# A change to a kernel

A Trainium2 kernel in raw Bass. Each change is traced through the code before it is run; then its result is given, and at the end why.

## The inputs

From the reference program:

~~~python
D_MODEL = 1024
BATCH = 1
SEQ = 2048
DEPTH = 1
DN_HEADS = 4
DN_HEAD_DIM = 128
DN_WIDTH = DN_HEADS * DN_HEAD_DIM
DN_CONV = 5
DN_CHUNK = 64
N_DIR = 2
SWA_Q_HEADS = 8
SWA_KV_HEADS = 2
SWA_HEAD_DIM = 64
SWA_WIDTH = SWA_Q_HEADS * SWA_HEAD_DIM
SWA_KV_WIDTH = SWA_KV_HEADS * SWA_HEAD_DIM
WINDOW = 128
BLOCK = 128
ROPE_THETA = 10000.0
EPS = 1e-6
MIX_WIDTH = DN_WIDTH + SWA_WIDTH
SPLITS = (DN_WIDTH, DN_WIDTH, DN_WIDTH, DN_WIDTH, N_DIR * DN_HEADS, N_DIR * DN_HEADS,
          SWA_WIDTH, SWA_KV_WIDTH, SWA_KV_WIDTH, SWA_WIDTH)
IN_WIDTH = 4 * DN_WIDTH + 2 * N_DIR * DN_HEADS + 2 * SWA_WIDTH + 2 * SWA_KV_WIDTH
CHUNK = 64
N_LEFT_CHUNKS = 8
BAND = (N_LEFT_CHUNKS + 1) * CHUNK
ATT_HEADS = 8
ATT_HEAD_DIM = 64
D_ATT = ATT_HEADS * ATT_HEAD_DIM
D_CONV = D_MODEL // 2
CONV_WIDTH = 3
MAX_REL = 128
N_REL = 2 * MAX_REL + 1
NEG_BIG = -1e30
IN_SIZES = (D_ATT, D_ATT, D_ATT, D_ATT, D_CONV, D_CONV, D_CONV, D_CONV, D_MODEL, D_MODEL)
IN_COLS = sum(IN_SIZES)
def setup_inputs(seed=0):
    out = dict(first_inputs(seed))
    for name, value in second_inputs(seed + 1).items():
        if name != "x":
            out[name + "_2"] = value
    return out
def setup_inputs(seed=0):
    import zlib
    import numpy as np
    out = dict(_drawn_inputs(seed))
    spreads = {}
    factors = {'norm_w': 3.812,
     'dn_out_norm_w': 19.309,
     'swa_q_norm_w': 8.0,
     'swa_k_norm_w': 8.0,
     'swa_sinks': 8.0,
     'rel_bias_2': 64.0,
     'conv_b_2': 64.0,
     'norm_g_2': 8.0,
     'w_att_out_2': 5.694}
    for name, (base, spread) in spreads.items():
        noise = np.random.default_rng([zlib.crc32(name.encode()), seed]).standard_normal(out[name].shape)
        drawn = base * np.exp(spread * noise) if base else spread * noise
        out[name] = __import__('jax').numpy.asarray(drawn.astype(out[name].dtype))
    for name, factor in factors.items():
        out[name] = (out[name] * factor).astype(out[name].dtype)
    return out
~~~

## The kernel

This version passes the check below. Parts that the changes do not touch are left out, as marked.

~~~python
from contextlib import ExitStack
import numpy as np
import concourse.bass as bass
from concourse import mybir
F32 = mybir.dt.float32
F32R = mybir.dt.float32r
I32 = mybir.dt.int32
ALU = mybir.AluOpType
ACT = mybir.ActivationFunctionType
AX_X = mybir.AxisListType.X
P = 128
SEQ = 2048
# ... lines 13 to 16 left out
NCOL = 512
GROUPS = SEQ // NCOL
# ... lines 19 to 29 left out
HD = 64
# ... lines 31 to 33 left out
LEVELS = (1, 2, 4, 8, 16, 32, 64)
HUGE = 3e38
START = 1
# ... lines 37 to 53 left out
    def sb(self, name, shape, dt=F32):
        return self.stack.enter_context(self.nc.sbuf_tensor(f"{self.name}_{name}", shape, dt))
# ... lines 56 to 62 left out
    def sems(self, name, n):
        return [self.sem(f"{name}{i}") for i in range(n)]
# ... lines 65 to 69 left out
        mm = nc.tensor.matmul(out, al, bh, start=False, stop=(last and i == n - 1))
# ... lines 71 to 89 left out
        mm = split_products(nc, out[:, at], [(whi[:, k, :], wlo[:, k, :], hi[:, k, at], lo[:, k, at])
                                             for k in range(KT)])
    return mm
def norm_project(nc, x, norm_row, consts, w_tiles, conv_w, hi, lo, out):
# ... lines 94 to 96 left out
    with Ctx(nc, "np", USED) as c:
        S = range(2)
        raw, whi, wlo = weight_tiles(c)
        wrow = c.sb("wrow", [P, DM])
        ident = c.sb("ident", [P, P])
# ... lines 102 to 117 left out
        turned = c.sems("turned", 2)
# ... lines 119 to 137 left out
        cols = [slice(g * NCOL, (g + 1) * NCOL) for g in range(GROUPS)]
# ... lines 139 to 145 left out
        def _(sp):
            def load_x(t):
                if t >= 4:
                    sp.wait_ge(turned[t % 2], t // 2 - 1 + START)
# ... lines 150 to 157 left out
            sp.dma_start(wrow[:], norm_row.to_broadcast([P, DM])).then_inc(norm_in, 16)
            sp.dma_start(ident[:], consts[:, C_ID * P:(C_ID + 1) * P]).then_inc(const_in, 16)
# ... lines 160 to 181 left out
        def _(act):
# ... lines 183 to 189 left out
            def round_rows(p):
                for e, t, s, at in rows_of(p):
                    act.wait_ge(turned[e], p + 1 + START)
# ... lines 193 to 225 left out
            for g in range(GROUPS + 1):
                if g < GROUPS:
                    act.wait_ge(piece_product[g], 1 + START)
                    nc.scalar.copy(pre[s][:, PAD + g * NCOL:PAD + (g + 1) * NCOL],
                                   pp[s][:, cols[g]]).then_inc(piece_copied[g], 1)
# ... lines 231 to 294 left out
        def _(pe):
            def turn(p):
                for e, t, s, at in rows_of(p):
                    pe.wait_ge(xs_ready[s], t // 4 + 1 + START)
                    pe.wait_ge(h_lo[e], p + START)
                    for k in range(KT):
                        part = slice(k * P, (k + 1) * P)
                        mm = nc.tensor.transpose(pt[e][:, part], xb[s][:, part], ident[:])
                    mm.then_inc(turned[e], 1)
# ... lines 304 to 336 left out
def rows_prepare(nc, w_groups, hi, lo, rows, consts, qkv, pack):
# ... lines 338 to 342 left out
    with Ctx(nc, "rp", USED) as c:
        S = range(2)
# ... lines 345 to 348 left out
        ident = c.sb("ident", [P, P])
# ... lines 350 to 390 left out
        def _(sp):
# ... lines 392 to 414 left out
            def store_rows(u):
# ... lines 416 to 418 left out
                sp.dma_start(rows[t, :, g * WR:(g + 1) * WR], ob[s][:]).then_inc(rows_stored[s], 16)
            load_fm(0)
            sp.dma_start(ident[:], consts[:, C_ID * P:(C_ID + 1) * P]).then_inc(const_in, 16)
# ... lines 422 to 550 left out
        def _(dve):
# ... lines 552 to 556 left out
            def front(v):
# ... lines 558 to 570 left out
                for dst, frm in ((out[s][:, 1, :], 2), (q_tok[:], 0)):
                    ins = nc.vector.tensor_tensor(dst.rearrange("p (h t) -> p h t", h=2), qk_p[s][:, frm:frm + 2, :],
                                                  norm[:, 2, frm:frm + 2].unsqueeze(2).to_broadcast([P, 2, P]), ALU.mult)
                ins.then_inc(normed[s], 1)
# ... lines 575 to 580 left out
            for v in range(HALVES):
# ... lines 582 to 589 left out
                for d in S:
                    ins = nc.vector.tensor_tensor(out[s][:, 5 * (1 - d), :].rearrange("p (h t) -> p h t", h=2),
                                                  kq_p[:, 0:2, :],
                                                  tri[:, d, :].unsqueeze(1).to_broadcast([P, 2, P]), ALU.mult)
                ins.then_inc(kq_masked, 1)
GA, GB = 2, 4
G_CUM, G_NBETA = range(GA)
G_BETA, G_EREST, G_NBETAE, G_ETOT = range(GB)
def gate_rows_decays(nc, w_group, hi, lo, out, consts, rows, dt_bias, a_log, gates):
    WIDTH = 512
    N = TILES * GATES
    with Ctx(nc, "pg", USED) as c:
# ... lines 602 to 651 left out
        def _(sp):
# ... lines 653 to 657 left out
            sp.dma_start(logits[:], rows[:, :, BETA_AT:BETA_AT + 2 * GATES].rearrange("t p c -> p t c")).then_inc(
# ... lines 659 to 662 left out
            sp.dma_start(bias[:], dt_bias.to_broadcast([P, GATES])).then_inc(loaded, 16)
            sp.dma_start(alog[:], a_log.to_broadcast([P, GATES])).then_inc(loaded, 16)
# ... lines 665 to 675 left out
        def _(act):
# ... lines 677 to 696 left out
            for d in range(2):
                at = slice(4 * d, 4 * d + 4)
# ... lines 699 to 706 left out
        def _(dve):
# ... lines 708 to 713 left out
            nc.vector.tensor_tensor(x[:], logits[:, :, GATES:2 * GATES], bias[:].unsqueeze(1).to_broadcast(bc),
# ... lines 715 to 727 left out
            nc.vector.tensor_tensor(g[:], x[:], rate[:].unsqueeze(1).to_broadcast(bc), ALU.mult).then_inc(rated, 1)
# ... lines 729 to 737 left out
            for d in range(2):
                at = slice(4 * d, 4 * d + 4)
                nc.vector.tensor_copy(pk[:, d, :, GA + G_BETA, :], beta[:, :, at]).then_inc(dve_packed, 1)
                nc.vector.tensor_scalar(pk[:, d, :, G_NBETA, :], beta[:, :, at], -1.0, None, ALU.mult).then_inc(
# ... lines 742 to 745 left out
        def _(pe):
            for t in range(TILES):
                s = t % 2
                at = slice(t * P, (t + 1) * P)
                if t == 4:
                    pe.wait_ge(decay_ready, 1 + START)
                    for d in range(2):
                        four = slice(4 * d, 4 * d + 4)
# ... lines 754 to 763 left out
def delta_scan(nc, consts, z_masks, t1_masks, pack, gates, o):
    W = DN_W
    NL = len(LEVELS) - 2
    HP = P // 2
    QP = P // 4
    D = range(2)
    B = range(2)
    at_half = [slice(g * HP, (g + 1) * HP) for g in B]
    cols = [slice(h * P, (h + 1) * P) for h in range(4)]
    with Ctx(nc, "ds", USED) as c:
        ident = c.sb("ident", [P, P])
        idc = c.sb("idc", [P, HP])
        zmask = c.sb("zmask", [P, 2 * NL, QP], I32)
        tmask = c.sb("tmask", [P, 2, QP], I32)
        kk = [c.sb(f"kk{d}", [P, W]) for d in D]
        ga = [c.sb(f"ga{d}", [P, GA, 4]) for d in D]
        pk = [[c.sb(f"pk{d}{b}", [P, 2, 5, W // 2]) for b in B] for d in D]
        gb = [[c.sb(f"gb{d}{b}", [P, GB, 4]) for b in B] for d in D]
        dec = [c.sb(f"dec{d}", [P, 4, P]) for d in D]
        erow = [[c.sb(f"erow{d}{b}", [P, W]) for b in B] for d in D]
        neg_m = [[c.sb(f"neg_m{d}{b}", [P, 4, P]) for b in B] for d in D]
        a_t = [[c.sb(f"a_t{d}{b}", [P, 4, P]) for b in B] for d in D]
        kdec = [[c.sb(f"kdec{d}{b}", [P, 4, P]) for b in B] for d in D]
# ... lines 787 to 793 stand in the diff
        uf = [c.sb(f"uf{d}", [P, 4, P]) for d in D]
        vd = [c.sb(f"vd{d}", [P, 4, P]) for d in D]
        vnew = [c.sb(f"vnew{d}", [P, 4, P]) for d in D]
        ob = [c.sb(f"ob{d}", [P, W]) for d in D]
        state = [c.sb(f"state{d}", [P, 4, P]) for d in D]
        ps = [c.ps(f"ps{d}", [P, 4, W]) for d in D]
        const_in = c.sem("const_in")
        preset = c.sem("preset")
        early_in = c.sems("early_in", 2)
        pack_in = [c.sems(f"pack_in{d}", 2) for d in D]
        row_done = c.sems("row_done", 2)
# ... lines 805 to 817 stand in the diff
        yx_copied = c.sems("yx_copied", 2)
        x_done = c.sems("x_done", 2)
        x_copied = c.sems("x_copied", 2)
        uf_copied = c.sems("uf_copied", 2)
# ... lines 822 to 837 left out
        def heads(ap):
            return ap.rearrange("p (h t) -> p h t", h=4)
# ... lines 840 to 843 left out
        def gate(ap):
            return ap.rearrange("p (c e) -> p c e", c=2).unsqueeze(3).to_broadcast([P, 2, 2, P])
        def half(ap, b, odd):
            return ap.rearrange("p h (a two b) -> p h a two b", two=2, b=b)[:, :, :, odd, :]
# ... lines 848 to 855 left out
        def _(sp):
            def load_early(i, d):
                sp.dma_start(kk[d][:].rearrange("p (c w) -> p c w", c=2), pack[tile_of(d, i), :, :, 6, :].rearrange(
                    "c p w -> p c w")).then_inc(early_in[d], 16)
                sp.dma_start(ga[d][:], gates[d, tile_of(d, i), :, 0:4 * GA].rearrange(
# ... lines 861 to 866 left out
            def step(j, b, more):
                i = 2 * j + b
                if more > 2:
                    for d in D:
                        sp.wait_ge(m_done[d], i + 3 + START)
                        load_early(i + 3, d)
                for d in D:
                    sp.wait_ge(o_copied[d], i + 1 + START)
                    sp.dma_start(o[d, tile_of(d, i)], ob[d][:]).then_inc(stored[d], 16)
                    if more > 1:
                        sp.wait_ge(state_done[d], i + 1 + START)
                        load_pack(i + 2, b, d)
            sp.dma_start(ident[:], consts[:, C_ID * P:(C_ID + 1) * P]).then_inc(const_in, 16)
            for d in D:
                load_early(0, d)
            for g in B:
                sp.dma_start(idc[at_half[g], :], consts[at_half[g], C_ID * P + g * HP:C_ID * P + (g + 1) * HP]).then_inc(
# ... lines 884 to 888 left out
            for d in D:
                sp.wait_ge(m_done[d], 1 + START)
# ... lines 891 to 893 left out
            for d in D:
                sp.wait_ge(m_done[d], 2 + START)
# ... lines 896 to 900 left out
        def _(pool):
# ... lines 902 to 909 left out
            def gate_q(i, b, d):
                pool.wait_ge(erow_done[d], i + 1 + START)
                nc.gpsimd.tensor_tensor(pairs(qg[d][b][:]), packed_heads(d, b, "q_fm"), pairs(heads(erow[d][b][:])),
                                        ALU.mult).then_inc(gated[d], 1)
            def intra(i, u, b, d):
# ... lines 915 to 917 left out
                nc.gpsimd.tensor_tensor(pairs(a_t[d][b][:]), packed_heads(d, b, "kq"), pairs(dec[d][:]),
                                        ALU.mult).then_inc(a_ready[d], 1)
            def step(j, b, more):
                i = 2 * j + b
                if more:
# ... lines 923 to 930 left out
            for d in D:
                pool.wait_ge(pack_in[d][0], 32 + START)
                pool.wait_ge(decay_done[d], 1 + START)
                nc.gpsimd.tensor_tensor(pairs(a_t[d][0][:]), packed_heads(d, 0, "kq"), pairs(dec[d][:]),
# ... lines 935 to 939 left out
            for d in D:
                gate_k(0, 0, d)
            steps(step)
        @block.vector
# ... lines 944 to 954 stand in the diff
                    rows = at_half[g]
                    ins = nc.vector.copy_predicated(half(t1[d][rows], 1, d)[:, :, :, 0],
# ... lines 957 to 972 stand in the diff
                    "p (h t) -> p h t", h=4)).then_inc(yx_copied[d], 1)
            def state_term(i, b, d):
                dve.wait_ge(ks_done[d], i + 1 + START)
                dve.wait_ge(v_gated[d], i + 1 + START)
                dve.wait_ge(vnew_done[d], i + START)
                for h in range(4):
                    ins = nc.vector.scalar_tensor_tensor(
                        out=vd[d][:, h, :], in0=ps[d][:, 2, cols[h]], scalar=gb[d][b][:, G_NBETAE, h:h + 1],
                        in1=vb[d][:, h, :], op0=ALU.mult, op1=ALU.add)
                ins.then_inc(vd_done[d], 1)
            def next_state(i, b, d):
                dve.wait_ge(kv_done[d], i + 1 + START)
                for h in range(4):
                    ins = nc.vector.scalar_tensor_tensor(out=state[d][:, h, :], in0=state[d][:, h, :],
                                                         scalar=gb[d][b][:, G_ETOT, h:h + 1],
                                                         in1=ps[d][:, 2, cols[h]], op0=ALU.mult, op1=ALU.add)
                ins.then_inc(state_done[d], 1)
            def step(j, b, more):
                i = 2 * j + b
# ... lines 992 to 997 stand in the diff
                            state_term(i, b, d)
                    if more > 1 and n == 3:
                        lower(i + 2, b, 0)
# ... lines 1001 to 1013 stand in the diff
            for d in D:
                nc.vector.memset(state[d][:], 0.0).then_inc(preset, 1)
                nc.vector.memset(uf[d][:], 0.0).then_inc(preset, 1)
                nc.vector.tensor_copy(t1[d][:], id4).then_inc(preset, 1)
                for n in range(NL):
                    nc.vector.tensor_copy(packed(z[d][:, n].rearrange("p h t -> p (h t)"), LEVELS[n + 1]),
                                          half(id4, LEVELS[n + 1], 1 - d)).then_inc(preset, 1)
            dve.wait_ge(preset, 2 * (3 + NL) + START)
            for d in D:
# ... lines 1023 to 1037 stand in the diff
            def differences(i, d, pair):
                act.wait_ge(row_done[d], i + 1 + START)
                if pair == 0:
                    act.wait_ge(m_done[d], i + START)
                    act.wait_ge(a_ready[d], i + START)
                for h in (2 * pair, 2 * pair + 1):
                    ins = nc.scalar.activation(dec[d][:, h, :], ps[d][:, 3, cols[h]], ACT.Abs, scale=-1.0,
                                               bias=ga[d][:, G_CUM, h:h + 1])
                if pair:
                    ins.then_inc(diff_done[d], 1)
            def decays(i, d):
                act.wait_ge(diff_done[d], i + 1 + START)
# ... lines 1050 to 1071 stand in the diff
                nc.scalar.copy(uf[d][at_half[d], :, at_half[1 - d]], ps[d][at_half[d], 0, 4 * HP:8 * HP].rearrange(
                    "p (h t) -> p h t", h=4)).then_inc(x_copied[d], 1)
            def copy_vnew(i, d):
                act.wait_ge(vnew_done[d], i + 1 + START)
                act.wait_ge(o_done[d], i + START)
                nc.scalar.copy(vnew[d][:], heads(ps[d][:, 2, :])).then_inc(vnew_copied[d], 1)
            def copy_o(i, d):
                act.wait_ge(o_done[d], i + 1 + START)
                act.wait_ge(stored[d], 16 * i + START)
                nc.scalar.copy(ob[d][:], ps[d][:, 3, :]).then_inc(o_copied[d], 1)
# ... lines 1082 to 1090 stand in the diff
                        if n == 3:
                            differences(i + 2, 1, 0)
                        if n == 4:
# ... lines 1094 to 1100 stand in the diff
                            differences(i + 2, 0, 1)
                        if n == 2:
                            decays(i + 2, 0)
                        if n == 3:
                            differences(i + 2, 1, 1)
                        if n == 4:
                            decays(i + 2, 1)
                    if n in (2, 3):
# ... lines 1109 to 1120 stand in the diff
                for d in D:
                    act.wait_ge(early_in[d], 32 * i + 32 + START)
                    differences(i, d, 0)
                    differences(i, d, 1)
                for d in D:
                    decays(i, d)
# ... lines 1127 to 1148 stand in the diff
            def row(i, d):
                pe.wait_ge(early_in[d], 32 * i + 32 + START)
                for h in range(4):
# ... lines 1152 to 1208 stand in the diff
                for h in range(4):
                    mm = nc.tensor.matmul(ps[d][:, 2, cols[h]], pk[d][b][:, h // 2, part(d, "k_fm"), cols[h % 2]],
                                          state[d][:, h, :], start=True, stop=True)
                mm.then_inc(ks_done[d], 1)
            def new_values(i, d):
                pe.wait_ge(uf_copied[d], i + 1 + START)
                pe.wait_ge(x_copied[d], i + 1 + START)
                pe.wait_ge(vd_done[d], i + 1 + START)
                for h in range(4):
                    mm = nc.tensor.matmul(ps[d][:, 2, cols[h]], uf[d][:, h, :], vd[d][:, h, :], start=True, stop=True)
                mm.then_inc(vnew_done[d], 1)
            def key_values(i, b, d):
                pe.wait_ge(gated[d], 2 * i + 2 + START)
                pe.wait_ge(vnew_copied[d], i + 1 + START)
                for h in range(4):
                    mm = nc.tensor.matmul(ps[d][:, 2, cols[h]], kdec[d][b][:, h, :], vnew[d][:, h, :], start=True,
                                          stop=True)
                mm.then_inc(kv_done[d], 1)
            def query_state(i, b, d, more):
                if more > 1:
# ... lines 1229 to 1231 left out
                for h in range(4):
                    nc.tensor.matmul(ps[d][:, 3, cols[h]], qg[d][b][:, h, :], state[d][:, h, :], start=(h == 0),
                                     stop=False, skip_group_check=True)
            def query_new(i, b, d):
                pe.wait_ge(a_ready[d], i + 1 + START)
                for h in range(4):
                    mm = nc.tensor.matmul(ps[d][:, 3, cols[h]], a_t[d][b][:, h, :], vnew[d][:, h, :], start=False,
                                          stop=(h == 3), skip_group_check=True)
                mm.then_inc(o_done[d], 1)
            def step(j, b, more):
                i = 2 * j + b
                for n in range(NL):
                    if more:
# ... lines 1245 to 1249 left out
                    if more > 1 and n == 1:
# ... lines 1251 to 1254 left out
                        new_values(i, n - 2)
                    if n == 4:
                        query_state(i, b, 0, more)
                        key_values(i, b, 0)
                    if more:
# ... lines 1260 to 1283 stand in the diff
                if n == 1:
                    for d in D:
                        pe.wait_ge(erow_done[d], 1 + START)
# ... lines 1287 to 1298 stand in the diff
    W = NH * HD
    HH = HD // 2
    KINDS = ((0, 8), (8, 10))
    UNITS = 4 * GROUPS
    PAIRS = TILES // 2
    with Ctx(nc, "gr", USED) as c:
        S = range(2)
# ... lines 1306 to 1309 left out
        ident = c.sb("ident", [P, P])
# ... lines 1311 to 1343 left out
        turned = c.sems("turned", 2)
# ... lines 1345 to 1349 left out
        def _(sp):
            def load_x(t):
# ... lines 1352 to 1354 left out
                sp.dma_start(x[t % 4][:], rows[t, :, SWQ_AT:SWQ_AT + W].rearrange("p (h d) -> p h d", h=NH)).then_inc(
                    x_in[t % 4], 16)
            def load_tables(p):
# ... lines 1358 to 1361 left out
                at = slice(2 * p, 2 * p + 2)
# ... lines 1363 to 1373 left out
            for a in range(2):
                sp.dma_start(wrow[:, a, :], norm_row[:, 8 * HD * a:8 * HD * a + HD].to_broadcast([P, HD])).then_inc(
# ... lines 1376 to 1380 left out
            sp.dma_start(ident[:], consts[:, C_ID * P:(C_ID + 1) * P]).then_inc(const_in, 16)
# ... lines 1382 to 1401 left out
        def _(pool):
            def table(p):
# ... lines 1404 to 1407 left out
                for a, b in ((0, HH), (HH, 0)):
                    for k in range(2):
                        ins = nc.gpsimd.tensor_tensor(sw[s][:, :, k, a:a + HH], tab[s][:, 1, :, a:a + HH],
                                                      wrow[:, k, b:b + HH].unsqueeze(1).to_broadcast([P, 2, HH]),
                                                      ALU.mult)
                ins.then_inc(sin_ready[s], 1)
            def crossed(t):
# ... lines 1415 to 1417 left out
                for a, b in ((0, HH), (HH, 0)):
                    for k, (h0, h1) in enumerate(KINDS):
                        ins = nc.gpsimd.tensor_tensor(
                            xr[s][:, h0:h1, a:a + HH], x[t % 4][:, h0:h1, b:b + HH],
                            sw[t // 2 % 2][:, s, k, a:a + HH].unsqueeze(1).to_broadcast([P, h1 - h0, HH]), ALU.mult)
                ins.then_inc(sined[s], 1)
# ... lines 1424 to 1430 left out
        def _(dve):
# ... lines 1432 to 1435 left out
            def table(p):
                s = p % 2
                dve.wait_ge(tab_in[s], 32 * (p // 2) + 32 + START)
                for k in range(2):
                    ins = nc.vector.tensor_tensor(cw[s][:, :, k, :], tab[s][:, 0],
                                                  wrow[:, k, :].unsqueeze(1).to_broadcast([P, 2, HD]), ALU.mult)
                ins.then_inc(cos_ready[s], 1)
# ... lines 1443 to 1455 left out
            def rotate(t):
# ... lines 1457 to 1463 left out
                for k, (h0, h1) in enumerate(KINDS):
                    ins = nc.vector.tensor_tensor(xc[:, h0:h1, :], x[t % 4][:, h0:h1, :],
                                                  cw[q][:, s, k, :].unsqueeze(1).to_broadcast([P, h1 - h0, HD]),
                                                  ALU.mult)
                ins.then_inc(cosed[s], 1)
# ... lines 1469 to 1473 left out
                dve.wait_ge(turned[s], t // 2 + START)
# ... lines 1475 to 1500 left out
        def _(act):
# ... lines 1502 to 1522 left out
            def copy_turned(t):
                s = t % 2
                act.wait_ge(turned[s], t // 2 + 1 + START)
# ... lines 1526 to 1553 left out
        def _(pe):
# ... lines 1555 to 1563 left out
            def turn(t):
                s = t % 2
                pe.wait_ge(scaled[s], t // 2 + 1 + START)
                pe.wait_ge(turn_copied[s], t // 2 + START)
                for a in range(5):
                    mm = nc.tensor.transpose(pt[s][:, a * P:(a + 1) * P], y[s][:, a, :], ident[:])
                mm.then_inc(turned[s], 1)
# ... lines 1571 to 1578 left out
def attention(nc, name, consts, load_tile, n_kt, bias_of, bias_shape, load_bias, sink_rows, lanes, shapes, span, out,
# ... lines 1580 to 1584 left out
    S = range(2)
    G = range(2)
    PAIRS = 4
    with Ctx(nc, name, USED) as c:
        ident = c.sb("ident", [P, P])
# ... lines 1590 to 1603 left out
        bank = 512 if n_kt * P <= 512 else 1024
# ... lines 1605 to 1614 left out
        turned = c.sems("turned", 2)
# ... lines 1616 to 1649 left out
        def _(sp):
            load_tile(sp, 0, qr, kr, vr, tile_in)
            sp.dma_start(ident[:], consts[:, C_ID * P:(C_ID + 1) * P]).then_inc(const_in, 16)
            for part in range(bias_parts):
                load_bias(sp, bias, part).then_inc(bias_in[part], 16)
            if sinks:
                for a in range(2):
                    sp.dma_start(sink[:, a, :], sink_rows.to_broadcast([P, 8])).then_inc(const_in, 16)
# ... lines 1658 to 1666 left out
        def _(pe):
            pe.wait_ge(const_in, 16 * n_const + START)
            def scores(now, m):
# ... lines 1670 to 1675 left out
                for a in range(0, n * P, 512):
                    w = min(512, n * P - a)
                    for g in G:
                        rows = slice(HD * g, HD * g + HD)
# ... lines 1680 to 1683 left out
            def turn(now, m, g):
                t, u, s, lo, n, b0 = now
                M = PAIRS * t + m
                pe.wait_ge(exp_done[g], M + 1 + START)
                wait(pe, pt_copied[1 - g], M + g)
                for a in range(n):
                    mm = nc.tensor.transpose(t_ps[:, a * P:(a + 1) * P], pr[m % 2][g][:, a * P:(a + 1) * P], ident[:])
                mm.then_inc(turned[g], 1)
# ... lines 1692 to 1712 left out
            def behind(before, now, m):
                t1, m1 = lagged(before, now, m, 1)
# ... lines 1715 to 1733 left out
        def _(dve):
            def denominators(now, half):
# ... lines 1736 to 1747 left out
                nc.vector.tensor_copy(rden[half][:].rearrange("p r (g d) -> p (r g) d", g=2),
                                      den[s][:, 3, at].unsqueeze(2).to_broadcast([P, 4, HD])).then_inc(den_inv[half], 1)
            def finish(now, half):
# ... lines 1751 to 1756 left out
                if gb is not None:
# ... lines 1758 to 1760 left out
                    ins = nc.vector.tensor_tensor(ob[s][:, pair, :], ob[s][:, pair, :], gb[s][:, pair, :], ALU.mult)
                    ins.then_inc(normed[s] if half else half_gated, 1)
# ... lines 1763 to 1812 left out
        def _(act):
            act.wait_ge(const_in, 16 * n_const + START)
            def exponent(now, m, g):
# ... lines 1816 to 1819 left out
                wait(act, turned[g], M - 1)
# ... lines 1821 to 1824 left out
            def copy_turned(now, m, g):
                t, u, s, lo, n, b0 = now
                M = PAIRS * t + m
                act.wait_ge(turned[g], M + 1 + START)
# ... lines 1829 to 1874 left out
def mix_output(nc, consts, delta_o, norm_row, sw_fm, gate_rows, gate_fm, raw, x, out):
    W = DN_W
    with Ctx(nc, "mo", USED) as c:
        S = range(2)
        ident = c.sb("ident", [P, P])
# ... lines 1880 to 1913 left out
        def _(sp):
# ... lines 1915 to 1922 left out
            sp.dma_start(ident[:], consts[:, C_ID * P:(C_ID + 1) * P]).then_inc(const_in, 16)
            sp.dma_start(wrow[:], norm_row.to_broadcast([P, P])).then_inc(const_in, 16)
# ... lines 1925 to 1943 left out
        def _(dve):
            def rows(j, t):
# ... lines 1946 to 1956 left out
                nc.vector.tensor_tensor(mix[s][:, 0:W].rearrange("p (h d) -> p h d", h=4),
                                        of[s][:, 0, :].rearrange("p (h d) -> p h d", h=4),
                                        st[s][:, 3, :].unsqueeze(2).to_broadcast(h4), ALU.mult).then_inc(
# ... lines 1960 to 1962 left out
                nc.vector.tensor_tensor(mv, mv, wrow[:].unsqueeze(1).to_broadcast(h4), ALU.mult).then_inc(
# ... lines 1964 to 1993 left out
        def _(act):
# ... lines 1995 to 1998 left out
            def split_hi(j, t):
                i, s, u = of_pair(j, t)
                act.wait_ge(m["turned"][s], u + 1 + START)
# ... lines 2002 to 2025 left out
        def _(pe):
            def turn(j, t):
                i, s, u = of_pair(j, t)
                pe.wait_ge(m["gated"][s], u + 1 + START)
                pe.wait_ge(m["lo_ready"][s], u + START)
                for k in range(4):
                    mm = nc.tensor.transpose(pt[s][:, k * P:(k + 1) * P], mix[s][:, k * P:(k + 1) * P], ident[:])
                mm.then_inc(m["turned"][s], 1)
# ... lines 2034 to 2053 left out
def norm_combine(nc, name, x, norm_row, consts, chi, clo, later, w_first, w_raw, w_split):
    PAIRS = TILES // 2
    with Ctx(nc, name, USED) as c:
        S = range(2)
# ... lines 2058 to 2060 left out
        ident = c.sb("ident", [P, P])
# ... lines 2062 to 2072 left out
        turned = c.sems("turned", 4)
# ... lines 2074 to 2097 left out
        def _(sp):
# ... lines 2099 to 2105 left out
            sp.dma_start(wrow[:], norm_row.to_broadcast([P, DM])).then_inc(w_in, 16)
            sp.dma_start(ident[:], consts[:, C_ID * P:(C_ID + 1) * P]).then_inc(const_in, 16)
# ... lines 2108 to 2124 left out
        def _(act):
            def roots(n):
                q = n % 2
                for e in S:
                    s = 2 * q + e
                    act.wait_ge(x_in[s], 16 * (n // 2) + 16 + START)
                    act.wait_ge(turned[s], n // 2 + START)
# ... lines 2132 to 2144 left out
            for n in range(PAIRS):
# ... lines 2146 to 2148 left out
                act.wait_ge(turned[2 * s], u + 1 + START)
# ... lines 2150 to 2155 left out
                act.wait_ge(turned[2 * s + 1], u + 1 + START)
# ... lines 2157 to 2165 left out
        def _(dve):
# ... lines 2167 to 2191 left out
            for n in range(PAIRS):
# ... lines 2193 to 2196 left out
                dve.wait_ge(turned[2 * s + 1], u + 1 + START)
# ... lines 2198 to 2216 left out
        def _(pe):
            pe.wait_ge(const_in, 16 + START)
            for n in range(PAIRS):
                u = n // 2
                for e in S:
# ... lines 2222 to 2226 left out
                    mm.then_inc(turned[s], 1)
# ... lines 2228 to 2235 left out
def project_second(nc, w_tiles, conv_w, consts, chi, clo, later, raw, w_split, qk, v_rows, z, yconv, sig):
# ... lines 2237 to 2252 left out
    with Ctx(nc, "pj", USED) as c:
        S = range(2)
        t1 = c.sb("t1", [P, K4W, P])
# ... lines 2256 to 2267 left out
        ident = c.sb("ident", [P, P])
# ... lines 2269 to 2316 left out
        def _(sp):
# ... lines 2318 to 2363 left out
            sp.dma_start(ident[:], consts[:, C_ID * P:(C_ID + 1) * P]).then_inc(const_in, 16)
# ... lines 2365 to 2581 left out
        def _(pool):
# ... lines 2583 to 2587 left out
            for u in range(N):
# ... lines 2589 to 2592 left out
                nc.gpsimd.tensor_tensor(t1[:], raw[0][1], raw[0][0], ALU.subtract).then_inc(t1_ready, 1)
# ... lines 2594 to 2597 left out
                nc.gpsimd.tensor_tensor(t2[:], raw[1][1], t1[:], ALU.subtract).then_inc(t2_ready, 1)
# ... lines 2599 to 2650 left out
def merge_branches(nc, att_fm, yconv, w_att, w_conv, sig, out):
    K4 = 4
    with Ctx(nc, "mb", USED) as c:
        S = range(2)
        G = range(GROUPS)
# ... lines 2656 to 2681 left out
        m_done = c.sem("m_done")
        stored = c.sem("stored")
        block = c.open_block()
        cols = [slice(g * NCOL, (g + 1) * NCOL) for g in G]
# ... lines 2686 to 2693 left out
        def _(sp):
# ... lines 2695 to 2698 left out
            def step(i, more):
                sp.wait_ge(m_done, i + 1 + START)
# ... lines 2701 to 2705 left out
            for g in G:
                sp.dma_start(az[g], att_fm[:, :, cols[g]].rearrange("m p t -> p m t")).then_inc(a_in[g], 16)
# ... lines 2708 to 2717 left out
        def _(act):
# ... lines 2719 to 2721 left out
            for g in G:
                act.dma_start(clo[:, :, cols[g]].bitcast(F32), yconv[:, :, cols[g]].rearrange("m p t -> p m t")).then_inc(
                    c_in[g], 16)
            split_whi(0, 0)
            for g in G:
                act.wait_ge(c_in[g], 16 + START)
                nc.scalar.copy(chi[:, :, cols[g]], clo[:, :, cols[g]].bitcast(F32)).then_inc(c_hi, 1)
                act.wait_ge(a_in[g], 16 + START)
                nc.scalar.copy(ahi[:, :, cols[g]], az[g]).then_inc(a_hi, 1)
# ... lines 2731 to 2737 left out
        def _(dve):
# ... lines 2739 to 2741 left out
            def step(i, s, more):
# ... lines 2743 to 2752 left out
                nc.vector.tensor_tensor(yb[:], ya[:], yb[:], ALU.add).then_inc(m_done, 1)
            split_wlo(0, 0)
            for g in G:
                dve.wait_ge(c_hi, g + 1 + START)
                nc.vector.tensor_tensor(clo[:, :, cols[g]], clo[:, :, cols[g]].bitcast(F32),
                                        chi[:, :, cols[g]].bitcast(F32), ALU.subtract).then_inc(c_lo, 1)
# ... lines 2759 to 2791 left out
        S = range(2)
# ... lines 2793 to 3073 left out
~~~

## The check

Each version is built for the chip and then run in the instruction-level simulator with its race detector on. The run must end, and the outputs must be finite and agree with the reference within bounds. A version can fail by a data race, a semaphore race, a deadlock, NaN or inf, wrong values, a read of memory that it has not written, or a refusal by the build. The simulator fills memory that was never written with NaN and refuses most reads of bytes that still belong to an earlier tile.

## Change 1, to the kernel above

~~~diff
--- before.py
+++ after.py
@@ -787,7 +787,7 @@
         qg = [[c.sb(f"qg{d}{b}", [P, 4, P]) for b in B] for d in D]
         vb = [c.sb(f"vb{d}", [P, 4, P]) for d in D]
         t1 = [c.sb(f"t1{d}", [P, 4, HP]) for d in D]
-        u = [c.sb(f"u{d}", [P, 4, HP]) for d in D]
+        u = [[c.sb(f"u{d}{b}", [P, 4, HP]) for b in B] for d in D]
         tt = [c.sb(f"tt{d}", [P, 4, HP]) for d in D]
         z = [c.sb(f"z{d}", [P, NL, 4, QP]) for d in D]
         yx = [c.sb(f"yx{d}", [P, 4, HP]) for d in D]
@@ -805,13 +805,15 @@
         erow_done = c.sems("erow_done", 2)
         diff_done = c.sems("diff_done", 2)
         decay_done = c.sems("decay_done", 2)
+        mk_done = c.sems("mk_done", 2)
         m_done = c.sems("m_done", 2)
         t1_done = c.sems("t1_done", 2)
-        u1_turned = c.sems("u1_turned", 2)
+        u1_done = c.sems("u1_done", 2)
         y_done = c.sems("y_done", 2)
         z_done = c.sems("z_done", 2)
         u_done = c.sems("u_done", 2)
         u_copied = c.sems("u_copied", 2)
+        tt_done = c.sems("tt_done", 2)
         t_turned = c.sems("t_turned", 2)
         t_copied = c.sems("t_copied", 2)
         yx_done = c.sems("yx_done", 2)
@@ -944,11 +946,11 @@
         def _(dve):
             def lower(i, b, d):
                 dve.wait_ge(decay_done[d], i + 1 + START)
-                for h in range(4):
-                    ins = nc.vector.scalar_tensor_tensor(out=neg_m[d][b][:, h, :], in0=kk[d][:, cols[h]],
-                                                         scalar=ga[d][:, G_NBETA, h:h + 1],
-                                                         in1=dec[d][:, h, :], op0=ALU.mult, op1=ALU.mult)
-                ins.then_inc(m_done[d], 1)
+                nc.vector.tensor_tensor(neg_m[d][b][:], heads(kk[d][:]), dec[d][:], ALU.mult).then_inc(mk_done[d], 1)
+                dve.wait_ge(mk_done[d], i + 1 + START)
+                nc.vector.tensor_tensor(neg_m[d][b][:], neg_m[d][b][:],
+                                        ga[d][:, G_NBETA, :].unsqueeze(2).to_broadcast([P, 4, P]),
+                                        ALU.mult).then_inc(m_done[d], 1)
             def first_level(i, b, d):
                 dve.wait_ge(m_done[d], i + 1 + START)
                 for g in B:
@@ -957,16 +959,22 @@
                                                     tmask[rows, d, :].unsqueeze(1).to_broadcast([HP, 4, QP]),
                                                     half(neg_m[d][b][rows, :, at_half[g]], 1, d)[:, :, :, 0])
                 ins.then_inc(t1_done[d], 1)
+            def first_turn(k, b, d):
+                dve.wait_ge(t1_done[d], k + 1 + START)
+                nc.vector.transpose(u[d][b][:], t1[d][:]).then_inc(u1_done[d], 1)
+            def turn(k, b, n, d):
+                dve.wait_ge(u_copied[d], k * NL + n + START)
+                nc.vector.transpose(tt[d][:], u[d][b][:]).then_inc(tt_done[d], 1)
             def fill(k, n, d):
                 dve.wait_ge(y_done[d], k * NL + n + 1 + START)
                 nc.vector.copy_predicated(
                     z[d][:, n], zmask[:, d * NL + n, :].unsqueeze(1).to_broadcast([P, 4, QP]),
                     ps[d][:, 0, 0:4 * QP].rearrange("p (h t) -> p h t", h=4)).then_inc(z_done[d], 1)
-            def last_level(k, d):
-                dve.wait_ge(u_copied[d], k * (NL + 1) + NL + 1 + START)
+            def last_level(k, b, d):
+                dve.wait_ge(u_copied[d], k * NL + NL + START)
                 dve.wait_ge(vnew_done[d], k + START)
                 for g in B:
-                    ins = nc.vector.tensor_copy(uf[d][at_half[g], :, at_half[g]], u[d][at_half[g]])
+                    ins = nc.vector.tensor_copy(uf[d][at_half[g], :, at_half[g]], u[d][b][at_half[g]])
                 ins.then_inc(uf_copied[d], 1)
                 dve.wait_ge(yx_done[d], k + 1 + START)
                 nc.vector.tensor_copy(yx[d][at_half[d]], ps[d][at_half[d], 0, 0:4 * HP].rearrange(
@@ -992,6 +1000,8 @@
                 for n in range(NL):
                     if more:
                         for d in D:
+                            if n > 0:
+                                turn(i + 1, 1 - b, n, d)
                             fill(i + 1, n, d)
                     if n == 0:
                         for d in D:
@@ -1001,13 +1011,15 @@
                     if n == 4:
                         if more > 1:
                             first_level(i + 2, b, 0)
+                            first_turn(i + 2, b, 0)
                         next_state(i, b, 0)
                 if more:
                     for d in D:
-                        last_level(i + 1, d)
+                        last_level(i + 1, 1 - b, d)
                 if more > 1:
                     lower(i + 2, b, 1)
                     first_level(i + 2, b, 1)
+                    first_turn(i + 2, b, 1)
                 next_state(i, b, 1)
             dve.wait_ge(const_in, 16 * N_CONST_DMA + START)
             id4 = idc[:].unsqueeze(1).to_broadcast([P, 4, HP])
@@ -1023,15 +1035,19 @@
                 dve.wait_ge(early_in[d], 32 + START)
                 lower(0, 0, d)
                 first_level(0, 0, d)
+                first_turn(0, 0, d)
             for n in range(NL):
                 for d in D:
+                    if n > 0:
+                        turn(0, 0, n, d)
                     fill(0, n, d)
                 if n == 3:
                     for d in D:
                         lower(1, 1, d)
             for d in D:
-                last_level(0, d)
+                last_level(0, 0, d)
                 first_level(1, 1, d)
+                first_turn(1, 1, d)
             steps(step)
         @block.scalar
         def _(act):
@@ -1050,22 +1066,14 @@
                 nc.scalar.activation(dec[d][:], dec[d][:], ACT.Exp, scale=-1.0).then_inc(decay_done[d], 1)
             def row_exponent(i, b, d):
                 nc.scalar.activation(erow[d][b][:], ps[d][:, 3, :], ACT.Exp).then_inc(erow_done[d], 1)
-            def copy_u1(k, d):
-                act.wait_ge(u1_turned[d], k + 1 + START)
-                act.wait_ge(uf_copied[d], k + START)
-                nc.scalar.copy(u[d][:], ps[d][:, 1, 0:4 * HP].rearrange("p (h t) -> p h t", h=4)).then_inc(
-                    u_copied[d], 1)
-            def copy_t(k, n, d):
-                act.wait_ge(t_turned[d], k * NL + n + START)
-                rows = at_half[d] if n == NL else slice(0, P)
+            def copy_t(k, d):
+                act.wait_ge(t_turned[d], k + 1 + START)
+                rows = at_half[d]
                 turned = ps[d][rows, 1, 0:4 * HP].rearrange("p (h t) -> p h t", h=4)
-                if n == 1:
-                    nc.scalar.copy(tt[d][:], turned).then_inc(t_copied[d], 1)
-                else:
-                    nc.scalar.copy(half(tt[d][rows], LEVELS[n], d), half(turned, LEVELS[n], d)).then_inc(t_copied[d], 1)
-            def copy_u(k, n, d):
+                nc.scalar.copy(half(tt[d][rows], LEVELS[NL], d), half(turned, LEVELS[NL], d)).then_inc(t_copied[d], 1)
+            def copy_u(k, b, n, d):
                 act.wait_ge(u_done[d], k * NL + n + 1 + START)
-                nc.scalar.copy(half(u[d][:], LEVELS[n + 1], 1 - d),
+                nc.scalar.copy(half(u[d][b][:], LEVELS[n + 1], 1 - d),
                                packed(ps[d][:, 0, 4 * QP:8 * QP], LEVELS[n + 1])).then_inc(u_copied[d], 1)
             def copy_x(k, d):
                 act.wait_ge(x_done[d], k + 1 + START)
@@ -1082,9 +1090,6 @@
             def step(j, b, more):
                 i = 2 * j + b
                 for n in range(NL):
-                    if more and n > 0:
-                        for d in D:
-                            copy_t(i + 1, n, d)
                     if more > 1:
                         if n == 2:
                             row_exponent(i + 2, b, 0)
@@ -1094,7 +1099,7 @@
                             row_exponent(i + 2, b, 1)
                     if more:
                         for d in D:
-                            copy_u(i + 1, n, d)
+                            copy_u(i + 1, 1 - b, n, d)
                     if more > 1:
                         if n == 1:
                             differences(i + 2, 0, 0)
@@ -1109,12 +1114,9 @@
                         copy_vnew(i, n - 2)
                 if more:
                     for d in D:
-                        copy_t(i + 1, NL, d)
+                        copy_t(i + 1, d)
                     for d in D:
                         copy_x(i + 1, d)
-                if more > 1:
-                    for d in D:
-                        copy_u1(i + 2, d)
                 for d in D:
                     copy_o(i, d)
             def rows_of(i, b):
@@ -1127,22 +1129,15 @@
                 for d in D:
                     row_exponent(i, b, d)
             rows_of(0, 0)
-            for d in D:
-                copy_u1(0, d)
             for n in range(NL):
-                if n > 0:
-                    for d in D:
-                        copy_t(0, n, d)
                 for d in D:
-                    copy_u(0, n, d)
+                    copy_u(0, 0, n, d)
                 if n == 1:
                     rows_of(1, 1)
             for d in D:
-                copy_t(0, NL, d)
+                copy_t(0, d)
             for d in D:
                 copy_x(0, d)
-            for d in D:
-                copy_u1(1, d)
             steps(step)
         @block.tensor
         def _(pe):
@@ -1152,57 +1147,55 @@
                     mm = nc.tensor.transpose(ps[d][:, 3, cols[h]], ga[d][:, G_CUM, h:h + 1].to_broadcast([P, P]),
                                              ident[:])
                 mm.then_inc(row_done[d], 1)
-            def turn(d, source, g, h):
-                rows = at_half[g]
-                return nc.tensor.matmul(ps[d][rows, 1, h * HP:(h + 1) * HP], source[rows, h, :], ident[rows, rows],
-                                        start=True, stop=True)
-            def turn_u1(k, d):
-                pe.wait_ge(t1_done[d], k + 1 + START)
-                for h in range(4):
-                    for g in B:
-                        mm = turn(d, t1[d], g, h)
-                mm.then_inc(u1_turned[d], 1)
             def level_y(k, b, n, d):
-                pe.wait_ge(u_copied[d], k * (NL + 1) + n + 1 + START)
+                if n == 0:
+                    pe.wait_ge(u1_done[d], k + 1 + START)
+                else:
+                    pe.wait_ge(u_copied[d], k * NL + n + START)
                 for h in range(4):
                     for g in B:
                         rows = at_half[g]
                         mm = nc.tensor.matmul(ps[d][rows, 0, h * QP:(h + 1) * QP], neg_m[d][b][rows, h, rows],
-                                              half(u[d][rows], LEVELS[n + 1], 1 - d)[:, h], start=True, stop=True)
+                                              half(u[d][b][rows], LEVELS[n + 1], 1 - d)[:, h], start=True, stop=True)
                 mm.then_inc(y_done[d], 1)
-                if n > 0:
-                    for h in range(4):
-                        for g in B:
-                            mm = turn(d, u[d], g, h)
-                    mm.then_inc(t_turned[d], 1)
             def level_u(k, n, d):
                 pe.wait_ge(z_done[d], k * NL + n + 1 + START)
                 if n > 0:
-                    pe.wait_ge(t_copied[d], k * NL + n + START)
+                    pe.wait_ge(tt_done[d], k * (NL - 1) + n + START)
                 for h in range(4):
                     for g in B:
                         rows = at_half[g]
                         mm = nc.tensor.matmul(ps[d][rows, 0, (4 + h) * QP:(5 + h) * QP], (tt if n else t1)[d][rows, h, :],
                                               z[d][rows, n, h, :], start=True, stop=True)
                 mm.then_inc(u_done[d], 1)
-            def last_y(k, b, d):
-                pe.wait_ge(u_copied[d], k * (NL + 1) + NL + 1 + START)
-                near, far = at_half[d], at_half[1 - d]
+            def last_y(k, b):
+                for d in D:
+                    pe.wait_ge(u_copied[d], k * NL + NL + START)
                 for h in range(4):
-                    mm = nc.tensor.matmul(ps[d][near, 0, h * HP:(h + 1) * HP], neg_m[d][b][far, h, near],
-                                          u[d][far, h, :], start=True, stop=True)
-                mm.then_inc(yx_done[d], 1)
+                    for d in D:
+                        near, far = at_half[d], at_half[1 - d]
+                        mm = nc.tensor.matmul(ps[d][near, 0, h * HP:(h + 1) * HP], neg_m[d][b][far, h, near],
+                                              u[d][b][far, h, :], start=True, stop=True)
+                        if h == 3:
+                            mm.then_inc(yx_done[d], 1)
                 for h in range(4):
-                    mm = turn(d, u[d], d, h)
-                mm.then_inc(t_turned[d], 1)
-            def last_x(k, d):
-                pe.wait_ge(yx_copied[d], k + 1 + START)
-                pe.wait_ge(t_copied[d], k * NL + NL + START)
-                near = at_half[d]
+                    for d in D:
+                        near = at_half[d]
+                        mm = nc.tensor.matmul(ps[d][near, 1, h * HP:(h + 1) * HP], u[d][b][near, h, :],
+                                              ident[near, near], start=True, stop=True)
+                        if h == 3:
+                            mm.then_inc(t_turned[d], 1)
+            def last_x(k):
+                for d in D:
+                    pe.wait_ge(yx_copied[d], k + 1 + START)
+                    pe.wait_ge(t_copied[d], k + 1 + START)
                 for h in range(4):
-                    mm = nc.tensor.matmul(ps[d][near, 0, (4 + h) * HP:(5 + h) * HP], tt[d][near, h, :],
-                                          yx[d][near, h, :], start=True, stop=True)
-                mm.then_inc(x_done[d], 1)
+                    for d in D:
+                        near = at_half[d]
+                        mm = nc.tensor.matmul(ps[d][near, 0, (4 + h) * HP:(5 + h) * HP], tt[d][near, h, :],
+                                              yx[d][near, h, :], start=True, stop=True)
+                        if h == 3:
+                            mm.then_inc(x_done[d], 1)
             def state_keys(i, u, b, d):
                 pe.wait_ge(pack_in[d][b], 32 * u + 32 + START)
                 pe.wait_ge(state_done[d], i + START)
@@ -1260,24 +1253,17 @@
                         for d in D:
                             level_u(i + 1, n, d)
                 if more:
-                    for d in D:
-                        last_y(i + 1, 1 - b, d)
+                    last_y(i + 1, 1 - b)
                 query_state(i, b, 1, more)
                 key_values(i, b, 1)
                 if more:
-                    for d in D:
-                        last_x(i + 1, d)
+                    last_x(i + 1)
                 query_new(i, b, 0)
-                if more > 1:
-                    for d in D:
-                        turn_u1(i + 2, d)
                 query_new(i, b, 1)
             pe.wait_ge(const_in, 16 * N_CONST_DMA + START)
             for d in D:
                 row(0, d)
             pe.wait_ge(preset, 2 * (3 + NL) + START)
-            for d in D:
-                turn_u1(0, d)
             for n in range(NL):
                 for d in D:
                     level_y(0, 0, n, d)
@@ -1287,12 +1273,8 @@
                         row(1, d)
                 for d in D:
                     level_u(0, n, d)
-            for d in D:
-                last_y(0, 0, d)
-            for d in D:
-                last_x(0, d)
-            for d in D:
-                turn_u1(1, d)
+            last_y(0, 0)
+            last_x(0)
             steps(step)
 def gates_rope(nc, w_tiles, hi, lo, gate_out, consts, rows, norm_row, cos, sin, out):
     NH = 10
~~~

### Trace

1. The hunks in order.
- `u` becomes `u[d][b]`, [P, 4, 64] fp32.
- Semaphores `mk_done`, `u1_done`, `tt_done` are added and `u1_turned` removed.
- `lower` becomes two `tensor_tensor` calls.
- `first_turn` and `turn` are added: `nc.vector.transpose` from `t1` into `u`, and from `u` into `tt`.
- `last_level` takes `b` and a new `u_copied` target.
- The DVE step and prologue gain `turn` and `first_turn` calls.
- ACT loses `copy_u1`; `copy_t` is kept only for the last level; `copy_u` takes `b`.
- PE loses `turn` and `turn_u1`. `level_y` at n = 0 waits on `u1_done`, and `level_u` waits on `tt_done`.
- `last_y` and `last_x` interleave d = 0 and d = 1. The PE step and prologue are adjusted to match.

2. Can a Vector transpose replace the 64-wide PE turn? The Trainium skill's VectorE page says the DVE transposes only independent 32×32 blocks. NL = 5, and level n joins blocks of `LEVELS[n+1]` = 2, 4, 8, 16, 32. Before level n the matrix is block diagonal with blocks of at most 32, so `turn` for n = 1..4 and `first_turn` meet only diagonal 32-blocks (rows 0–31 with columns 0–31, rows 32–63 with columns 32–63). The off-diagonal blocks are zero: `t1` starts as `id4`, and `first_turn` rewrites all of `u[d][b]`. After level 4 the block is 64 wide, and there the PE transpose in `last_y` remains. `copy_t` refreshes column half d at width 32, where the new block lands. The values hold.

3. `lower`: kk·dec, then times `G_NBETA`. The second call reads the first one's result after `dve.wait_ge(mk_done[d], i + 1 + START)`. There is one `mk_done` per call, so tiles 0, 1, 2 need 1, 2, 3. `m_done` fires after both reads of the inputs, so the loads and `differences` that wait on it still follow them.

4. Counts.
- `u_copied` now rises 5 per tile. `turn(k, n)` waits 5k+n, `level_y` the same, `last_level` and `last_y` 5k+5. For k = 0: 1, 2, 3, 4, then 5; for k = 7, n = 4: 39, which is after `copy_u(7, 3)`.
- `tt_done` rises 4 per tile and `level_u` waits 4k+n.
- `t_turned`, `t_copied` and `u1_done` rise once per tile and are waited at k+1.

All agree.

5. Does `turn` overwrite `tt` while it is read? At n = 1, `u_copied` 5k+1 comes from `copy_u(k, 0)`, behind `u_done` of `level_u(k, 0)`, which PE issues after `last_x(k-1)`. MATMULs complete in program order. For n > 1 the same chain passes through `level_u(k, n-1)`. ACT's `copy_t(k-1)` finished before `last_x(k-1)` by `t_copied`. Covered.

6. Does `first_turn(i+2, b, d)` overwrite `u[d][b]` under a reader of tile i? PE's last reads are in `last_y(i)`. DVE has since passed `fill(i+1, …)`, whose `y_done` increments are on later matmuls. ACT's writes to that tile were waited through `u_copied`. For `t1`, the reader `level_u(i+1, 0)` precedes `copy_u(i+1, 0)`, on which `turn(i+1, …, 1, d)` waited. The transpose's own input is held by `dve.wait_ge(t1_done[d], k + 1 + START)`. Both closed.

7. Can the new order deadlock? In one level the chain is `level_y` → `fill` → `level_u` → `copy_u` → next `turn` → next `level_u`; each link is earlier in its queue. `first_turn(1, 1, d)` needs only `t1_done`. No cycle shows.

8. What did the removed waits order besides `u`? Formerly `level_y(k, …, 0, d)` waited for `u_copied` 6k+1, the increment of `copy_u1(k, d)`. On ACT that copy stood after `copy_x(k-1, d)`: in the prologue `copy_x(0, d)` then `copy_u1(1, d)`, in the step `copy_x(i+1, d)` then `copy_u1(i+2, d)`. ScalarE is strict FIFO, so that wait also implied that `copy_x` was done. Now n = 0 has only `pe.wait_ge(u1_done[d], k + 1 + START)`, from DVE.

9. Which memory does that expose? `ps[d]` is [P, 4, 512] fp32, so index 0 of its second dimension is one 2 KiB bank.
- `copy_x(k-1, d)` reads `ps[d][at_half[d], 0, 4 * HP:8 * HP]`, columns 256–511.
- `level_y(k, …, 0, d)` writes `ps[d][rows, 0, h * QP:(h + 1) * QP]`, columns 0–127, both row halves.

The bytes are disjoint, but the bank is the same and the quadrants of `at_half[d]` are shared. The PSUM page says a TensorE write and a ScalarE access on one bank × quadrant collide even at disjoint columns.

10. Does another wait order them? Prologue, d = 0: DVE runs `last_level(0, 0, 0)`, `first_level(1, 1, 0)`, `first_turn(1, 1, 0)`, then `last_level(0, 0, 1)`. `last_x(0)` now waits `yx_copied` for both d, so `u1_done[0]` = 2 is already due by then. PE issues `last_x(0)`, whose `x_done` lets ACT start `copy_x(0, 0)`; PE goes on to `steps(step)`, whose level 0 for tile 1 needs just `u1_done`. DVE's chain to `u1_done` contains `u_copied`, `vnew_done`, `yx_done` and `m_done`, none of them after `copy_x`.
The first PE wait on `x_copied` is in `new_values`, at n = 2 or 3.

11. A middle trip: between `last_x(i+1)` and `level_y(i+2, …, 0, d)` stand `query_new(i, b, 0)` and `query_new(i, b, 1)`, which wait on `a_ready` from Pool. `state_keys` waits on `pack_in` and `state_done`; the latter comes through `key_values` and `vnew_copied`, and ACT issues `copy_vnew(i)` before `copy_x(i+1)`. Nothing there follows `copy_x`. Lines 1245 to 1249 are left out; no printed line gives the missing order.

12. The rest of the PE hunk: the interleaved `last_y` and `last_x` use different banks for d = 0 and d = 1. `last_x` waits on `yx_copied` and `t_copied` before writing bank 0 and reading `tt`. `last_y` writes bank 1 only after the earlier `t_copied`. These hold.

13. Weighing: the arithmetic, the counts and the new buffers close. The one fault is the lost order between `copy_x(k-1, d)` and `level_y(k, …, 0, d)` on bank 0 of `ps[d]`, met first as tile 0 passes to tile 1. The legality of a 3-D fp32 Vector transpose is a smaller uncertainty on which the Trainium skill does not say. The forecast is a data race by PSUM bank conflict.

Verdict before the run: it fails with a data race (chance of passing: 21 in 100).

### Result

The version failed with a data race.

~~~text
PsumBankConflict: PSUM bank conflict (core 0): Activation READ(ds_ps0) and the earlier PE WRITE(ds_ps0) both use PSUM bank 0, partitions 0-31, and nothing orders them: the earlier instruction is PE instruction #3554 and engine Activation is only synchronized with PE instructions through #3546.
Prior Instruction I-10468 :  PE Matmult out=[dt.float32@ds_ps0_set+96:[[2048, 64], [1, 32]]] in=[dt.float32@ds_u01_set+194:[[256, 64], [4, 16], [1, 2]], dt.float32@ds_neg_m01_set+384:[[512, 64], [1, 64]]] start_tensor_calc=True stop_tensor_calc=True tile_size=(64, 64) tile_position=(0, 0) 
Current Instruction I-9294 : ACT TensorCopy wait:S[ds_x_done0]>=2 out=[dt.float32@ds_uf0_set+64:[[512, 64], [128, 4], [1, 64]]] in=[dt.float32@ds_ps0_set+256:[[2048, 64], [1, 256]]]  update:S[ds_x_copied0]++1
~~~

## Trying a fix

Steps 8 to 10 found it. PE #3554 reads `u01` and `neg_m01` at step 2: `level_y` of tile 1, n = 0, d = 0. ACT I-9294, at `x_done0` >= 2, is `copy_x(0, 0)`. Waiting at n = 0 on `x_copied[d]` restores the lost order for both d.

~~~diff
--- before.py
+++ after.py
@@ -1151,4 +1151,5 @@
                 if n == 0:
                     pe.wait_ge(u1_done[d], k + 1 + START)
+                    pe.wait_ge(x_copied[d], k + START)
                 else:
                     pe.wait_ge(u_copied[d], k * NL + n + START)
~~~

`copy_x` rises once per tile, so k increments mean that tile k-1 is read out; k = 0 passes at `START`. Its matmuls in `last_x(k-1)` stand earlier on PE, and the old code waited at the same place behind the same ACT copy, so a deadlock is unlikely. `fill` follows through `y_done`. The remaining risk is a second lost order resting on left-out lines, or wrong values later; both look small. Chance of passing: 89 in 100.

The patched version passed the check.

The run confirms that `x_copied[d]` was the missing order and that the added wait causes no deadlock; nothing ran on a chip. The "step 2" above is the block size `LEVELS[1]`: the message's pattern for `u01` takes runs of two elements, with a step of 4 between runs. It cures the fault. What it gives up is the overlap of `copy_x(k-1, d)` with the level 0 matmuls of tile k, including those for rows `at_half[1 - d]`, whose quadrants `copy_x` does not read. The printed lines show no second place to mend.

## Why change 1 failed

The PSUM page gives the deciding rule: a TensorE write and a ScalarE read in one bank × quadrant collide even at disjoint columns. Before the change, ScalarE queue order put `copy_u1(k, d)` behind `copy_x(k-1, d)`, so the `u_copied` wait in `level_y` protected bank 0. By that page a chip would be harmed when they overlap, with `PSUM_COLLISION` and wrong reads (not run).

The trace in hindsight. The forecast before the first run was right. Steps 8 to 10 decided it, and they hold: the lost `copy_u1` order, the shared bank 0 and the handover from tile 0 to tile 1. Step 11 admits that for middle trips it rests on left-out lines; the message settles only the handover to tile 1. The doubt over a 3-D fp32 Vector transpose is settled for the build and simulator, since the patched version keeps it and passes.

To carry over. When a copy through ScalarE is replaced by work on another engine, list which earlier ScalarE accesses to a PSUM bank the old semaphore wait also covered by queue order, and check that the next access to that bank × quadrant by another engine still waits for them, even at disjoint columns.
